# A change to a kernel

A Trainium2 kernel in raw Bass. Each change is traced through the code before it is run; then its result is given, and at the end why.

## The inputs

From the reference program:

~~~python
D_MODEL = 1024
BATCH = 1
SEQ = 256
DEPTH = 2
N_A = DEPTH // 2
N_B = DEPTH - N_A
D_FF = 2816
LRU_WIDTH = D_MODEL
LRU_BLOCKS = 4
LRU_BW = LRU_WIDTH // LRU_BLOCKS
CONV_W = 4
LRU_C = 8.0
N_HEADS = 16
HEAD_DIM = 64
D_ATTN = N_HEADS * HEAD_DIM
Q_BLOCK = 128
EPS = 1e-6
GRID_W = 64
CTX_LEN = 256
FOUR_GROUPS = 4
FOUR_GC = D_MODEL // 8
FOUR_WIDTH = FOUR_GROUPS * FOUR_GC
NA_HEADS = 8
NA_HEAD_DIM = D_MODEL // 16
NA_WIDTH = NA_HEADS * NA_HEAD_DIM
NA_WIN_ROWS = 8
NA_WIN_COLS = 16
POOL_SIZES = (2, 4, 8, 16)
POOL_GC = D_MODEL // len(POOL_SIZES)
MLP_HIDDEN = 4 * D_MODEL
N_MOD = 6
RMS_EPS = 1e-6
N_EVEN = (DEPTH + 1) // 2
N_ODD = DEPTH // 2
_drawn_inputs = setup_inputs
def setup_inputs(seed=0):
    out = dict(first_inputs(seed))
    for name, value in second_inputs(seed + 1).items():
        if name != "x":
            out[name + "_2"] = value
    return out
def setup_inputs(seed=0):
    import zlib
    import numpy as np
    out = dict(_drawn_inputs(seed))
    spreads = {}
    factors = {'ffn1_norm': 8.0,
     'mix_norm': 4.568,
     'a_b_r': 8.0,
     'a_b_i': 8.0,
     'kv_norm': 5.112,
     'k_norm': 8.0,
     'q_norm': 8.0,
     'ffn2_norm': 8.0,
     'norm1_g_2': 7.466,
     'norm2_g_2': 14.7,
     'q_norm_g_2': 24.853,
     'k_norm_g_2': 8.0,
     'rpb_2': 64.0,
     'pool_scale_2': 28.168}
    for name, (base, spread) in spreads.items():
        noise = np.random.default_rng([zlib.crc32(name.encode()), seed]).standard_normal(out[name].shape)
        drawn = base * np.exp(spread * noise) if base else spread * noise
        out[name] = __import__('jax').numpy.asarray(drawn.astype(out[name].dtype))
    for name, factor in factors.items():
        out[name] = (out[name] * factor).astype(out[name].dtype)
    return out
~~~

## The kernel

This version passes the check below. Parts that the changes do not touch are left out, as marked.

~~~python
from contextlib import ExitStack
import numpy as np
from concourse import bass, mybir
F32 = mybir.dt.float32
F32R = mybir.dt.float32r
ALU = mybir.AluOpType
ACT = mybir.ActivationFunctionType
AX_X = mybir.AxisListType.X
P = 128
D = 1024
T = 256
NC = D // P
FF = 2816
FFS = FF // P
MLP = 4096
MLS = MLP // P // 2
# ... lines 17 to 21 left out
UNIT = 1024
RING = 8
AHEAD = 6
LAG = 2
OPS_AT = 4160
GROUPS = [(0, 0), (0, 1), (0, 4), (0, 5), (0, 2), (0, 3), (0, 6), (0, 7), (0, 8), (0, 9), (0, 10), (0, 11)]
GROUPS += [(1, _n) for _n in range(12)]
HOME = {"ffn0": range(0, 4), "ffn1": range(4, 8), "ffn2": range(8, 13), "ffn3": range(13, 18), "mlp0": range(18, 22),
# ... lines 30 to 54 left out
UNITS = _n
assert UNITS % RING == 0
def unit_at(name, kind, j):
    return AT[name] + ORDER[name].index((kind, j))
# ... lines 59 to 86 left out
CC = {"ident": 0, "ones": 128, "tri": 256, "stick": 384, "colmask": 768}
# ... lines 88 to 94 left out
OPS = {n: i for i, n in enumerate("ffn0 mix0 y ffn1 kv ffn2 mix1 att ffn3 even mixed mlp0 pool mlp1".split())}
ACC = {n: i for i, n in enumerate("ffn0 rec gate wout ffn1 k v ffn2 q wo ffn3 k2 fq2 v2 woe mlp0 pool mlp1".split())}
RD = {n: i for i, n in enumerate("ffn0 rec gate wout ffn1 k v ffn2 wo ffn3 k2 fq2 v2 woe mlp0 pool mlp1".split())}
NORMS = "start ffn0 wout ffn1 ctx ffn2 wo ffn3 woe pool".split()
NRM = {n: i for i, n in enumerate(NORMS)}
NORM_BANK = {n: 0 for n in ("start", "wout", "ctx", "wo", "ffn3", "woe", "pool")}
PE_SUMS = ["ffn3"]
POOL_SUMS = {"ctx": 0}
DVE_SUMS = {n: i for i, n in enumerate(n for n in NORMS if n not in PE_SUMS and n not in POOL_SUMS)}
ROOTS = {n: i for i, n in enumerate(n for n in NORMS if n != "ffn2")}
TS = T + 2
KCOL = 300
POOL_REACH = [1, 2, 4, 8]
CTX_FROM = 10
ATT_PUMP = [AT["wo"] + 4, AT["wo"] + 6] + [AT["ffn3"] + _g for _g in range(6)]
# ... lines 110 to 122 stand in the diff
        self.params_in = sem("params_in")
        self.consts_in = sem("consts_in")
        self.mixer_consts_in = sem("mixer_consts_in")
# ... lines 126 to 133 left out
        self.unit_used = sem("unit_used")
        self.operand_hi = sem("operand_hi")
        self.operand_ready = sem("operand_ready")
        self.acc_ready = sem("acc_ready")
# ... lines 138 to 145 left out
        self.up_ready = sem("up_ready")
        self.up_scaled = sem("up_scaled")
        self.up_copied = sem("up_copied")
# ... lines 149 to 158 stand in the diff
        self.shift_hi = sem("shift_hi")
        self.shift_lo = sem("shift_lo")
        self.hid_f32 = sem("hid_f32")
        self.first_down = sem("first_down")
        self.hid_hi_ready = sem("hid_hi_ready")
        self.hid_ready = sem("hid_ready")
# ... lines 165 to 262 left out
def build(nc, stream, x_in, ctx_in, small, consts, late, poolmat, tab, out):
    with ExitStack() as es:
        def sb(name, cols, dt=F32):
            return es.enter_context(nc.sbuf_tensor(name, [P, cols], dt))
        raw = sb("raw", RING * UNIT)
        w_hi = sb("w_hi", RING * UNIT, F32R)
        w_lo = sb("w_lo", RING * UNIT, F32R)
        x_t = sb("x", NC * T)
        hid_hi_t = sb("hid_hi", 2 * 512, F32R)
        hid_lo_t = sb("hid_lo", 2 * 512, F32R)
        u_t = sb("u", OPS_AT + NC * 2 * T, F32R)
        rstd = sb("rstd", T)
        nrm = sb("nrm", 1024)
        prm = sb("prm", NSMALL)
        cst = sb("cst", NCONST)
        mod_t = sb("mod", 2 * NMOD * NC * 2)
        tiny = sb("tiny", NC * len(TY))
# ... lines 280 to 286 stand in the diff
        u_all = u_t[:, 0:4 * NC * T].rearrange("p (k t) -> p k t", k=NC)
        u_both, u_hi = u_all[:, :, 0:2 * T], u_all[:, :, T:3 * T]
        u_hif = u_t[:, 0:4 * NC * T].bitcast(F32).rearrange("p (k t) -> p k t", k=NC)[:, :, T:3 * T]
        m_ops = u_t[:, 0:OPS_AT].rearrange("p (k t) -> p k t", k=NC)
        m_hi, m_lo = m_ops[:, :, 0:TS], m_ops[:, :, TS + 2:2 * TS + 2]
# ... lines 292 to 300 stand in the diff
        hid_lo = hid_lo_t[:, :].rearrange("p (s t) -> p s t", s=2)
        hid_hif = hid_hi_t[:, :].bitcast(F32).rearrange("p (s t) -> p s t", s=2)
        ff_hi = hid_hi_t[:, :].rearrange("p (s t) -> p s t", s=4)
# ... lines 304 to 307 left out
        whole = [buf5[:, 0:UNIT], buf5[:, UNIT:2 * UNIT]]
# ... lines 309 to 322 left out
        ident, ones, tri = (cst[:, CC[n]:CC[n] + P] for n in ("ident", "ones", "tri"))
# ... lines 324 to 331 left out
        def part(l, n, k=None, c=0):
            if k is None:
                return mod[:, l, NC * n:NC * (n + 1), c]
            return mod[:, l, NC * n + k, c:c + 1]
# ... lines 336 to 339 left out
        def half(b):
            return slice(b * 512, (b + 1) * 512)
        def bank2(b):
            return psum[:, b, :].rearrange("p (k t) -> p k t", k=2)
        def over2(row):
            return row.unsqueeze(1).broadcast_to([P, 2, T])
        def sem(name):
            return es.enter_context(nc.semaphore(name))
        S = Signals(sem)
        raw_landed = [sem(f"raw_landed{n}") for n in range(RING // 2)]
# ... lines 350 to 352 left out
        def _(sp):
            sp.dma_start(prm[:, :], small).then_inc(S.params_in, 16)
            def load(pair, src, i=0):
                slot = pair % (RING // 2)
                sp.dma_start(raw[:, 2 * slot * UNIT:2 * (slot + 1) * UNIT], src).then_inc(raw_landed[slot], 16)
            for pair in range(RING // 2):
# ... lines 359 to 362 left out
                if pair == 1:
                    sp.dma_start(cst[:, 0:CC["tri"]], consts[:, 0:CC["tri"]]).then_inc(S.consts_in, 16)
            with sp.Fori(1, UNITS // RING) as i:
                for slot in range(RING // 2):
                    sp.wait_ge(S.lo_ready, RING * i + 2 * slot + 2 - RING)
# ... lines 368 to 370 left out
        def _(pool):
            gp = nc.gpsimd
            def sum_squares(n):
                m = POOL_SUMS[NORMS[n]]
                for b in range(1, 4):
# ... lines 376 to 379 left out
                    gp.tensor_tensor(a, a, buf[4][:, half(b)], ALU.add).then_inc(S.pool_sum, 1)
# ... lines 381 to 401 left out
            for n, name in enumerate(NORMS):
                if name == "ffn0":
                    sum_groups("ffn0")
# ... lines 405 to 407 left out
                    sum_groups("ffn1")
                if name == "woe":
                    sum_groups("ffn2")
                    sum_groups("ffn3")
                    pool.wait_ge(S.acc_ready, 4 * ACC["ffn3"] + 4)
# ... lines 413 to 419 left out
                    sum_groups("mlp0")
                if name in POOL_SUMS:
                    sum_squares(n)
            sum_groups("mlp1")
        @block.scalar
        def _(act):
            sc = nc.scalar
            nxt = [0]
            def split_hi(c):
# ... lines 429 to 431 left out
                act.wait_ge(raw_landed[slot // 2], 16 * (c // RING + 1))
                before = [n for n in range(c - RING, -1, -RING) if n not in MOD_UNIT and n not in WHOLE]
                if before:
                    act.wait_ge(S.unit_used, SPLIT[before[0]] + 1)
                u = slice(slot * UNIT, (slot + 1) * UNIT)
                sc.activation(w_hi[:, u], raw[:, u], ACT.Copy).then_inc(S.hi_ready, 1)
# ... lines 438 to 451 left out
            def square(n, src, b):
                if b == 0 and n:
                    act.wait_ge(S.ms_psum, n)
                sc.activation(buf[4][:, half(b)], src[:, half(b)], ACT.Square).then_inc(S.sq_ready, 1)
# ... lines 456 to 474 left out
                root(name)
            def normed_operand(n, shift):
                for k in range(NC):
# ... lines 478 to 483 stand in the diff
                    if j >= PLAIN:
                        act.wait_ge(S.up_ready, h0 + j + 1)
                        sc.activation(low_sums, psum[:, UP_BANK[j]:UP_BANK[j] + 2, 0:T], ACT.Copy).then_inc(S.up_copied, 1)
                    act.wait_ge(S.up_scaled, h0 + j + 1)
                    sc.activation(sil, t2[:, 0:T], ACT.Silu).then_inc(S.gated, 1)
                    pump_one(ahead)
                    act.wait_ge(S.hid_f32, h0 + j + 1)
                    sc.activation(ff_hi[:, j % 4, :], h32[:, 0:T], ACT.Copy).then_inc(S.hid_hi_ready, 1)
                for j in range(FFS - 2):
                    hidden(j, unit_at(name, "down", j) if j >= 2 else 0)
                    pump_to(c0 + RING + j if j < 2 else unit_at(name, "down", j))
                    if name == "ffn2" and CTX_FROM <= j < CTX_FROM + NC:
# ... lines 496 to 514 left out
            def sqrelu(name):
                c0, h0, m = AT[name], STEPS[name], int(name == "mlp1")
                assert nxt[0] == c0 + AHEAD + 2
                last = min(end_of(name) + 4, UNITS)
                def pumped(j):
                    return min(unit_at(name, "up", j + 1) + 1 + RING + int(MODS_AT[name][j + 1] > 0), last - 1 - 2 * (j == MLS - 2)) if j + 1 < MLS else last - 1
                def relu(j):
                    act.wait_ge(S.up_scaled, h0 + j + 1)
# ... lines 523 to 527 left out
                def copy_sums(j):
                    act.wait_ge(S.up_ready, h0 + j + 1)
                    bank = 4 + 2 * (j % 2)
                    sc.activation(mlp_sums, psum[:, bank:bank + 2, T:2 * T], ACT.Copy).then_inc(S.up_copied, 1)
                def hi(j):
                    act.wait_ge(S.hid_f32, h0 + j + 1)
                    if j == 2:
                        act.wait_ge(S.first_down, m + 1)
                    sc.activation(hid_hi[:, j % 2, :], h32, ACT.Copy).then_inc(S.hid_hi_ready, 1)
# ... lines 537 to 545 stand in the diff
                pump_to(c0 + RING - 1)
                relu(2)
                hi(1)
                pump_to(c0 + 9)
                hi(2)
                pump_to(pumped(2))
                for j in range(3, MLS):
# ... lines 553 to 562 stand in the diff
                            both_hi(k)
                    if name == "mlp0" and j == 8:
                        sc.activation(ps_hi, part(1, 0).unsqueeze(2).broadcast_to([P, NC, 2]), ACT.Copy)\
                          .then_inc(S.pool_shift_hi, 1)
# ... lines 567 to 590 left out
            act.wait_ge(S.mod_summed, HOME["ffn0"][-1] + 1)
# ... lines 592 to 602 left out
            def r_gate(n):
# ... lines 604 to 606 left out
                for k in (2 * n, 2 * n + 1):
                    sc.activation(r[:, k, :], bank2(n)[:, k % 2, :], ACT.Tanh, bias=ty("brh", k), scale=0.5).then_inc(S.r_read, 1)
            def i_gate(n):
                act.wait_ge(S.i_ready, n + 1)
                for k in (2 * n, 2 * n + 1):
                    sc.activation(ig[:, k, :], bank2(n)[:, k % 2, :], ACT.Tanh, bias=ty("bih", k), scale=0.5).then_inc(S.i_read, 1)
            def r_tanh(n):
                if n == 0:
                    act.wait_ge(S.ms_psum, NRM["ffn0"] + 1)
# ... lines 616 to 622 left out
            def mult_root(b):
                act.wait_ge(S.lru_m2, b + 1)
                sc.activation(buf[4][:, half(b)], buf[4][:, half(b)], ACT.Sqrt).then_inc(S.lru_sqrt, 1)
            def gelu(b):
                act.wait_ge(S.acc_read, 4 * RD["gate"] + b + 1)
                sc.activation(buf[1][:, half(b)], buf[1][:, half(b)], ACT.Gelu_apprx_tanh).then_inc(S.gelu_done, 1)
# ... lines 629 to 778 left out
            for m in range(4):
                act.wait_ge(S.k2_turned, m + 1)
                sc.activation(buf[1][:, half(m)], psum[:, 4 + m, :], ACT.Identity, scale=col("kg2")).then_inc(S.k2_out, 1)
            pump_to(AT["v2"] + 2)
            for tt in range(2):
                act.wait_ge(S.acc_ready, 4 * ACC["fq2"] + tt + 1)
                sc.activation(buf[4][:, half(tt)], psum[:, tt, :], ACT.Copy).then_inc(S.f_out, 1)
# ... lines 786 to 792 left out
            def mixed_hi(g):
# ... lines 794 to 796 left out
                sc.activation(hid_hi[:, g % 2, 0:T], psum[:, 6, 0:T], ACT.Copy).then_inc(S.mixed_hi, 1)
            def four_hi(g):
                act.wait_ge(S.dft3, g + 1)
                sc.activation(u_hi[:, g, 0:T], psum[:, 7, 0:T], ACT.Copy).then_inc(S.operand_hi, 1)
            dft1_out(0)
            pump_to(AT["woe"])
            for b in range(2):
                act.wait_ge(S.acc_read, 4 * RD["fq2"] + 2 * b + 2)
                sc.activation(buf[0][:, half(b)], buf[0][:, half(2 + b)], ACT.Square).then_inc(S.q2_sq, 1)
# ... lines 806 to 821 left out
            for b in range(2):
                sc.activation(buf[0][:, half(2 + b)], psum[:, 4 + b, :], ACT.Identity, scale=col("qg2")).then_inc(S.q2_out, 1)
# ... lines 824 to 829 left out
            def na_turn(i):
# ... lines 831 to 835 left out
                sc.activation(dst, psum[:, 6, :].rearrange("p (k q) -> p k q", k=4), ACT.Copy).then_inc(S.na_tout, 1)
            def na_hi(m):
                act.wait_ge(S.na_o, m + 1)
                sc.activation(u_hi[:, 4 + m, 0:T], bank2(7)[:, m % 2, :], ACT.Copy).then_inc(S.operand_hi, 1)
            na_exp(0)
            na_exp(1)
            for kt in range(2):
                act.wait_ge(S.acc_ready, 4 * ACC["v2"] + kt + 1)
                sc.activation(buf[3][:, half(kt)], psum[:, kt, :], ACT.Copy).then_inc(S.v2_out, 1)
# ... lines 845 to 855 left out
            pump_to(AT["mlp0"] + AHEAD - 1)
            act.wait_ge(S.acc_ready, 4 * ACC["woe"] + 1)
            shift_operand(0)
# ... lines 859 to 866 stand in the diff
            sc.preload_act_table_set("sqrt_and_others")
            act.wait_ge(S.mod_biased, 1)
            pump_to(AT["mlp1"] + 3)
            for b in range(4):
                mlp_hi("mlp0", "H1", b)
                if b == 0:
                    shift_operand(1)
                sc.activation(buf[4][:, half(b)], x_t[:, half(b)], ACT.Square).then_inc(S.tok_sq, 1)
            pump_to(AT["mlp1"] + 4)
            for h in range(2):
                act.wait_ge(S.shift_rows, h + 1)
                sc.activation(buf[1][:, half(h)], psum[:, 2 + h, :], ACT.Copy).then_inc(S.shift_copied, 1)
# ... lines 879 to 889 left out
            for b in range(4):
                act.wait_ge(S.acc_read, 4 * RD["mlp1"] + b + 1)
                act.dma_start(out[:, half(b)], x_t[:, half(b)]).then_inc(S.out_done, 16)
        @block.vector
        def _(dve):
# ... lines 895 to 901 left out
            def split_lo(c):
# ... lines 903 to 906 left out
                if c in WHOLE:
                    dve.wait_ge(raw_landed[c % RING // 2], 16 * (c // RING + 1))
# ... lines 909 to 911 left out
                ve.tensor_tensor(w_lo[:, u], raw[:, u], w_hi[:, u].bitcast(F32), ALU.subtract).then_inc(S.lo_ready, 1)
# ... lines 913 to 921 left out
            def modulate(c, g, q):
                dve.wait_ge(raw_landed[(c % RING) // 2], 16 * (c // RING + 1))
# ... lines 924 to 937 left out
                first = macs[0]
                if ctx:
                    mac_done(accumulate(ctx_acc[n], w[0], 2 * q, 1))
                dve.wait_ge(S.mod_mac, first)
                ins = accumulate(acc, w[1], 2 * q + 1, 0)
                if ctx:
                    mac_done(ins)
                    dve.wait_ge(S.mod_mac, first + 1)
# ... lines 946 to 1062 left out
            def swiglu(name):
                c0, h0 = AT[name], STEPS[name]
                def hidden(j, between=0):
                    dve.wait_ge(S.up_ready, h0 + j + 1)
                    b, both = UP_BANK[j], t2.rearrange("p (k t) -> p k t", k=2)
                    if j < PLAIN:
                        ve.tensor_tensor(both, bank2(b), over2(rstd[:, :]), ALU.mult).then_inc(S.up_scaled, 1)
                    else:
# ... lines 1071 to 1074 left out
                        ve.tensor_tensor(both, both, over2(rstd[:, :]), ALU.mult).then_inc(S.up_scaled, 1)
                    pump_one(between)
                    dve.wait_ge(S.gated, h0 + j + 1)
                    ve.tensor_tensor(h32[:, 0:T], sil, t2[:, T:2 * T], ALU.mult).then_inc(S.hid_f32, 1)
                    pump_one(between)
                    dve.wait_ge(S.hid_hi_ready, h0 + j + 1)
                    ve.tensor_tensor(ff_lo[:, j % 4, :], h32[:, 0:T], ff_hif[:, j % 4, :], ALU.subtract)\
                      .then_inc(S.hid_ready, 1)
# ... lines 1083 to 1091 left out
            def context_operand(k):
# ... lines 1093 to 1096 left out
                if k:
                    dve.wait_ge(S.ctx_hi, k)
                    ve.scalar_tensor_tensor(u_lo(k - 1, T), cx[:, k - 1, :], part(0, 0, k - 1, 1),
                                            u_hif[:, k - 1, T:2 * T], ALU.add, ALU.subtract).then_inc(S.ctx_lo, 1)
            def add_bias(l, at, end, c=0):
                link(ve.tensor_tensor(mod[:, l, at:end, c], mod[:, l, at:end, c],
                                      prm[:, COL["bmod"] + 48 * l + at:COL["bmod"] + 48 * l + end], ALU.add))
            def modulation_in(last):
                dve.wait_ge(S.mod_in, 16 * (last + 1))
            def scale_gain(dst, l, n, gain, c=0):
                link(ve.scalar_tensor_tensor(ty(dst, n=NC), part(l, n, c=c), 1.0, col(gain, n=NC), ALU.add, ALU.mult))
            def sqrelu(name):
                c0, h0, m = AT[name], STEPS[name], int(name == "mlp1")
                gain = "H2" if m else "G2"
                assert nxt[0] == c0 + (AHEAD + 2 if name == "mlp0" else AHEAD)
                last = min(end_of(name) + 4, UNITS)
                def pumped(j):
                    return min(unit_at(name, "up", j + 1) + 1 + RING, last - 1 - 2 * (j == MLS - 2)) if j + 1 < MLS else last - 1
                def scaled(j, dst, shift, bank):
                    dve.wait_ge(S.up_ready, h0 + j + 1)
                    ve.tensor_copy(ty(shift, n=2).unsqueeze(2), psum[:, bank:bank + 2, T:T + 1])
                    ve.tensor_tensor(dst.rearrange("p (k t) -> p k t", k=2), psum[:, bank:bank + 2, 0:T],
                                     over2(rstd[:, :]), ALU.mult).then_inc(S.up_scaled, 1)
                def added(j):
                    bank = 4 + 2 * (j % 2)
                    dve.wait_ge(S.up_copied, 4 * (FFS - PLAIN) + m * (MLS - WIDE) + j - WIDE + 1)
                    ve.tensor_tensor(t2.rearrange("p (k t) -> p k t", k=2), psum[:, bank:bank + 2, 0:T], mlp_sums, ALU.add)\
                      .then_inc(S.up_scaled, 1)
                def squared(j):
                    if j in (1, 2):
                        dve.wait_ge(S.hid_ready, h0 + j)
# ... lines 1128 to 1131 left out
                    else:
                        dve.wait_ge(S.up_scaled, h0 + j + 1)
                        ve.scalar_tensor_tensor(h32, t2, 0.0, t2, ALU.max, ALU.mult).then_inc(S.hid_f32, 1)
                def low(j):
                    dve.wait_ge(S.hid_hi_ready, h0 + j + 1)
                    ve.tensor_tensor(hid_lo[:, j % 2, :], h32, hid_hif[:, j % 2, :], ALU.subtract).then_inc(S.hid_ready, 1)
                v = ck(buf[3])
                def both_full(k):
                    ve.scalar_tensor_tensor(v[:, k, :], x[:, k, :], ty(gain, k), rstd[:, :], ALU.mult, ALU.mult).then_inc(S.both_full, 1)
                def both_lo(k):
# ... lines 1142 to 1150 stand in the diff
                pump_to(c0 + AHEAD)
                low(0)
                scaled(2, third, "s_third", 2)
                pump_to(c0 + RING - 1)
                squared(1)
                pump_to(c0 + RING)
# ... lines 1157 to 1159 left out
                pump_to(c0 + 2 + RING)
                low(2)
                pump_to(pumped(2))
                for j in range(3, MLS):
# ... lines 1164 to 1167 left out
                    if 3 < j < MLS - 2:
                        pump_one(pumped(j))
                    squared(j)
                    if 3 < j < MLS - 2:
                        pump_one(pumped(j))
                    low(j)
                    if 3 < j < 8:
                        for k in (2 * j - 8, 2 * j - 7):
                            both_lo(k)
# ... lines 1177 to 1189 stand in the diff
            link(ve.tensor_tensor(ty("negabs", n=NC), ty("relu", n=NC), ty("q", n=NC), ALU.add))
            ve.tensor_scalar(ty("negabs", n=NC), ty("negabs", n=NC), -1.0, None, ALU.mult).then_inc(S.lam_abs, 1)
            ve.tensor_scalar(ty("brh", n=NC), col("br", n=NC), 0.5, None, ALU.mult).then_inc(S.lam_ready, 1)
# ... lines 1193 to 1195 left out
            gain_operand_lo("ffn0", "ffn1_0", 0, 4)
            pump_to(1)
            gain_operand_lo("ffn0", "ffn1_0", 4)
# ... lines 1199 to 1215 left out
            def xc_lo(b):
                dve.wait_ge(S.xc_hi, b + 1)
                ve.tensor_tensor(u_lo(slice(2 * b, 2 * b + 2), T), xc[:, 2 * b:2 * b + 2, :],
                                 u_hif[:, 2 * b:2 * b + 2, T:2 * T], ALU.subtract).then_inc(S.xc_lo, 1)
# ... lines 1220 to 1258 left out
            def y_lo(b):
                dve.wait_ge(S.operand_hi, NC * OPS["y"] + 2 * b + 2)
                ve.tensor_tensor(u_lo(slice(2 * b, 2 * b + 2)), ck(buf[1])[:, 2 * b:2 * b + 2, :],
                                 u_hif[:, 2 * b:2 * b + 2, 0:T], ALU.subtract).then_inc(S.operand_ready, 4 if b == 1 else 2)
# ... lines 1263 to 1521 left out
            for kt in range(2, 4):
                acc_ready("v2", kt)
                ve.tensor_copy(buf[3][:, half(kt)], psum[:, kt, :]).then_inc(S.acc_read, 2)
# ... lines 1525 to 1588 left out
            mlp_operand("mlp1", "H2", 0)
            pool_x(1)
            scale_z(3)
            mlp_operand("mlp1", "H2", 1)
            pool_x(2)
            mlp_operand("mlp1", "H2", 2)
            pool_x(3)
            add_squares("pool", 0)
            add_squares("pool", 1)
            mlp_operand("mlp1", "H2", 3)
            add_squares("pool", 2)
            add_squares("pool", 3)
# ... lines 1601 to 1608 stand in the diff
            te = nc.tensor
            def unit_ready(c, i=0):
                pe.wait_ge(S.lo_ready, RING * i + c + 1)
# ... lines 1612 to 1615 left out
            def norm_sum(name):
# ... lines 1617 to 1628 left out
                if n == 0:
                    pe.wait_ge(S.consts_in, 16)
# ... lines 1631 to 1634 left out
            def product(dst, c, at, hi, lo, first, last, begins=None):
# ... lines 1636 to 1638 left out
                if done:
                    ins.then_inc(S.unit_used, done)
# ... lines 1641 to 1644 left out
            def all_k(c, i, dst, w=T):
                unit_ready(c, i)
                for k in range(NC):
                    hi, lo = (u_hi[:, k, 0:T], u_lo(k)) if w == T else (m_hi[:, k, 0:w], m_lo[:, k, 0:w])
                    ins = product(dst, c, k * P, hi, lo, k == 0, k == NC - 1)
                return ins
            def by_chunk(c, op, dsts, done, w=T, shared=True, between=None):
                unit_ready(c + len(dsts) - 1)
                for k in range(NC):
                    operand(op, k)
                    hi, lo = (u_hi[:, k, 0:T], u_lo(k)) if w == T else (m_hi[:, k, 0:w], m_lo[:, k, 0:w])
                    for s in range(len(dsts)):
                        ins = product(dsts[s], c + s, k * P, hi, lo,
                                      k == 0 and (s % 2 == 0 or not shared), k == NC - 1,
                                      begins=int(k == (NC - 1 if s else 2 if between else 0)))
# ... lines 1660 to 1664 left out
            def one_k(c, i, hi, lo, b0, first, last, free=None):
                unit_ready(c, i)
                for n in range(NC):
                    if free and n % 2 == 0:
                        free(n // 2)
                    ins = product(bank2(b0 + n // 2)[:, n % 2, :], c, n * P, hi, lo, first and n % 2 == 0, last)
                    if last and n % 2:
                        ins.then_inc(S.acc_ready, 1)
                return ins
# ... lines 1674 to 1680 left out
            def diagonal_block(c, n, b0, t0, done, begins=None):
                if n % 2 == 0:
                    unit_ready(c)
                for kk in range(2):
                    for mo in range(2):
                        k = 2 * n + kk
                        ins = product(bank2(b0 + n)[:, mo, :], c, ((n % 2) * 4 + kk * 2 + mo) * P,
                                      u_hi[:, k, t0:t0 + T], u_lo(k, t0), kk == 0 and mo == 0, kk == 1,
                                      begins=None if begins is None else begins * (kk == 0 and mo == 0))
                ins.then_inc(done, 1)
            def up(c, i, j, bank, h0):
                if not isinstance(j, int) or j > 2:
                    pe.wait_ge(S.up_scaled, h0 + j - 1)
                all_k(c, i, bank2(bank)[:, 0, :])
                all_k(c + 1, i, bank2(bank)[:, 1, :]).then_inc(S.up_ready, 1)
            def wide_hi(c, i, bank, both=u_both):
                at = (c % RING) * UNIT
                pe.wait_ge(S.hi_ready, (RING - 2) * i + SPLIT[c])
                for k in range(NC):
                    ins = te.matmul(bank2(bank), w_hi[:, at + k * P:at + (k + 1) * P], both[:, k, :], start=k == 0, stop=False,
                                    skip_group_check=True)
                    if k == 0:
                        first = ins
                return first
            def wide_lo(c, i, bank, at_half=1, hi=u_hi):
                at = (c % RING) * UNIT
                unit_ready(c, i)
                for k in range(NC):
                    ins = te.matmul(bank2(bank)[:, at_half, :], w_lo[:, at + k * P:at + (k + 1) * P], hi[:, k, 0:T], start=False,
                                    stop=k == NC - 1, skip_group_check=True)
                    if k == 0:
                        first = ins
                return first, ins
            def wide_up(c, i, j, bank, h0, a0):
                if not isinstance(j, int) or j > PLAIN + 1:
                    pe.wait_ge(S.up_added, a0 + j - PLAIN - 1)
                else:
                    pe.wait_ge(S.up_scaled, h0 + j - 1)
                wide_hi(c, i, bank).then_inc(S.unit_used, 1)
                wide_hi(c + 1, i, bank + 1)
                wide_lo(c, i, bank)
                first, last = wide_lo(c + 1, i, bank + 1)
# ... lines 1723 to 1728 stand in the diff
                    pe.wait_ge(S.hid_ready, h0 + j + 1)
                    one_k(c, i, ff_hi[:, slot, :], ff_lo[:, slot, :], 0, first, last)
                first = [bank2(UP_BANK[j])[:, n, :] for j in range(2) for n in range(2)]
                if name == "ffn0":
                    by_chunk(c0, name, first[:1], S.up_ready)
                    all_k(c0 + 1, 0, first[1]).then_inc(S.up_ready, 1)
                    up(c0 + 2, 0, 1, UP_BANK[1], h0)
                else:
                    by_chunk(c0, name, first, S.up_ready)
                norm_sum(norm)
                free()
                up(unit_at(name, "up", 2), 0, 2, UP_BANK[2], h0)
                up(unit_at(name, "up", 3), 0, 2, UP_BANK[3], h0)
# ... lines 1742 to 1754 left out
            def sqrelu(name, norm, between=None):
                c0, h0, m = AT[name], STEPS[name], int(name == "mlp1")
                def up_pair(j):
                    c, bank = unit_at(name, "up", j), 4 + 2 * (j % 2) if j != 2 else 2
                    if j > 2:
                        pe.wait_ge(S.up_scaled, h0 + max(j - 1, 3))
                    if j >= WIDE:
                        if j == WIDE:
                            pe.wait_ge(S.both_lo, NC * (m + 1))
                        wide_hi(c, 0, bank, m_both).then_inc(S.unit_used, 1)
                        wide_hi(c + 1, 0, bank + 1, m_both)
                        wide_lo(c, 0, bank, 0, m_both)
                        began, done = wide_lo(c + 1, 0, bank + 1, 0, m_both)
                        began.then_inc(S.unit_used, 1)
                        done.then_inc(S.up_ready, 1)
                        begun[0] = c + 1
# ... lines 1771 to 1818 stand in the diff
                pe.wait_ge(S.shift_lo, 1 if name == "mlp0" else 2)
                by_chunk(c0, name, [psum[:, 4 + n, 0:TS] for n in range(3)], S.up_ready, TS, False, between)
                norm_sum(norm)
                all_k(c0 + 3, 0, psum[:, 7, 0:TS], w=TS).then_inc(S.up_ready, 1)
                up_pair(2)
# ... lines 1824 to 1836 stand in the diff
            def gate_chunk(k, done):
                unit_ready(GATE_UNITS[k])
                for n in range(NC):
                    ins = product(bank2(4 + n // 2)[:, n % 2, :], GATE_UNITS[k], n * P, u_hi[:, k, 0:T], u_lo(k),
                                  k == 0 and n % 2 == 0, k == NC - 1, begins=done * (n == 0))
# ... lines 1842 to 1881 left out
            def token_product(dst, c, at, k, tt, first, last, t0=0):
                w, t = slice((c % RING) * UNIT + at, (c % RING) * UNIT + at + 512), slice(t0 + tt * P, t0 + (tt + 1) * P)
                ins = te.matmul(dst, u_hi[:, k, t], w_hi[:, w], start=first, stop=False)
                if begun[0] != c:
                    ins.then_inc(S.unit_used, 1)
# ... lines 1887 to 1901 left out
            def scale_columns():
                pe.wait_ge(S.kv_scale, 1)
                for m, src in enumerate((rstd[:, 0:P], rstd[:, P:T], ms[:, 0:P], ms[:, P:T])):
                    ins = te.matmul(psum[:, 7, KCOL + 2 * m:KCOL + 2 * m + 2], src, ident[:, 0:2], start=m == 0, stop=True,
                                    skip_group_check=True)
# ... lines 1907 to 1963 left out
            def sums_after(g):
# ... lines 1965 to 1972 left out
                te.matmul(psum[:, 5, 0:T].rearrange("p (h c) -> p h c", h=2), tri, s[:, :, T:STICK], start=True, stop=True,
                          skip_group_check=True).then_inc(S.cum_ready, 1)
# ... lines 1975 to 2211 left out
            def pool_shift(g):
                for kk in range(2):
                    k = 2 * g + kk
                    hi, lo = (u[:, k, 0:1].broadcast_to([P, P]) for u in (ps_hi, ps_lo))
# ... lines 2216 to 2220 left out
            def token_sums():
                pe.wait_ge(S.tok_ssq, 1)
                for qt in range(2):
                    ins = te.matmul(psum[:, 0, 2 * qt:2 * qt + 2], buf[4][:, qt * P:(qt + 1) * P], ones[:, 0:2], start=qt == 0, stop=True,
                                    skip_group_check=True)
                ins.then_inc(S.tok_psum, 1)
            def pool_tokens(g):
# ... lines 2228 to 2231 left out
                for mo in range(2):
                    for qt in range(2):
                        lo, hi = (P - reach, T) if qt else (0, P + reach)
# ... lines 2235 to 2251 left out
def weight_stream(w):
# ... lines 2253 to 2259 left out
    def halves(m):
# ... lines 2261 to 2314 left out
def shape_constants():
# ... lines 2316 to 2335 left out
    for g in range(4):
        w = 2 << g
        lo, hi = np.clip(t - w // 2, 0, T), np.clip(t + w - w // 2, 0, T)
# ... lines 2339 to 2370 left out
~~~

## The check

Each version is built for the chip and then run in the instruction-level simulator with its race detector on. The run must end, and the outputs must be finite and agree with the reference within bounds. A version can fail by a data race, a semaphore race, a deadlock, NaN or inf, wrong values, a read of memory that it has not written, or a refusal by the build. The simulator fills memory that was never written with NaN and refuses most reads of bytes that still belong to an earlier tile.

## Change 1, to the kernel above

~~~diff
--- before.py
+++ after.py
@@ -110,13 +110,15 @@
 ATT_LO = [AT["wo"] + _n for _n in (2, 2, 3, 5, 7, 9, 11, 13)]
 PLAIN = 4
 WIDE = 9
-TOKENS = MLS - 2
+TOKENS = MLS - 1
 UP_BANK = [4, 5, 7, 6] + [4 + 2 * (_j % 2) for _j in range(PLAIN, FFS)]
 NA_PUMP = [AT["woe"] + _n for _n in (4, 5, 6, 7, 8, 9, 9, 10)]
 GATE_UNITS = [AT["gates"] + _n for _n in (0, 1, 2, 4, 8, 9, 10, 11)]
 R_UNITS = [AT["gates"] + _n for _n in (3, 6)]
 I_UNITS = [AT["gates"] + _n for _n in (5, 7)]
 FFN_AT = {f"ffn{_n}": _n for _n in range(4)}
+TURN_ORDER = (0, 2, 1, 3)
+TURN_AT = {"mlp0": 0, "mlp1": 1}
 STEPS = {"ffn0": 0, "ffn1": FFS, "ffn2": 2 * FFS, "ffn3": 3 * FFS, "mlp0": 4 * FFS, "mlp1": 4 * FFS + MLS}
 class Signals:
     def __init__(self, sem):
@@ -149,10 +151,10 @@
         self.both_full = sem("both_full")
         self.both_hi = sem("both_hi")
         self.both_lo = sem("both_lo")
-        self.ident_ready = sem("ident_ready")
         self.tok_sums = sem("tok_sums")
-        self.sums_hi = sem("sums_hi")
-        self.sums_lo = sem("sums_lo")
+        self.sums_copied = sem("sums_copied")
+        self.turned = sem("turned")
+        self.turned_added = sem("turned_added")
         self.up_added = sem("up_added")
         self.gated = sem("gated")
         self.relu_done = sem("relu_done")
@@ -280,7 +282,6 @@
         buf = [sb(f"buf{n}", 2048) for n in range(5)]
         buf5 = sb("buf5", NC * (T + CONV - 1))
         mod_row = sb("mod_row", 512)
-        ident_r = sb("ident_r", P, F32R)
         pool_sh = sb("pool_sh", 4 * NC, F32R)
         psum = es.enter_context(nc.psum_tensor("psum", [P, 8, 512], F32))
         x = x_t[:, :].rearrange("p (k t) -> p k t", k=NC)
@@ -292,9 +293,8 @@
         m_hif = u_t[:, 0:OPS_AT].bitcast(F32).rearrange("p (k t) -> p k t", k=NC)[:, :, 0:TS]
         m_both = u_t[:, OPS_AT:].rearrange("p (k t) -> p k t", k=NC)
         m_bothf = u_t[:, OPS_AT:].bitcast(F32).rearrange("p (k t) -> p k t", k=NC)
-        sums = u_t[:, 0:8 * 512].rearrange("p (k t) -> p k t", k=8)
-        sum_hi, sum_lo = sums[:, 0:4, :], sums[:, 4:8, :]
-        sum_hif = u_t[:, 0:4 * 512].bitcast(F32).rearrange("p (k t) -> p k t", k=4)
+        tok_home = {"ffn0": buf[2][:, :].rearrange("p (k t) -> p k t", k=4), "ffn1": buf[2][:, :].rearrange("p (k t) -> p k t", k=4), "ffn2": buf[3][:, :].rearrange("p (k t) -> p k t", k=4), "ffn3": buf[2][:, :].rearrange("p (k t) -> p k t", k=4),
+                    "mlp0": buf[1][:, :].rearrange("p (k t) -> p k t", k=4), "mlp1": buf[1][:, :].rearrange("p (k t) -> p k t", k=4)}
         ps_hi, ps_lo = (pool_sh[:, 2 * NC * n:2 * NC * (n + 1)].rearrange("p (k t) -> p k t", k=NC) for n in range(2))
         ps_hif = pool_sh[:, 0:2 * NC].bitcast(F32).rearrange("p (k t) -> p k t", k=NC)
         hid_hi = hid_hi_t[:, :].rearrange("p (s t) -> p s t", s=2)
@@ -478,6 +478,10 @@
                     act.wait_ge(S.full_ready, NC * n + k + 1)
                     sc.activation(u_hi[:, k, 0:T], ck(buf[3])[:, k, :], ACT.Identity, bias=shift(k))\
                       .then_inc(S.operand_hi, 1)
+            def copy_tokens(name, i):
+                b = TURN_ORDER[i]
+                act.wait_ge(S.tok_sums, 4 * TURN_AT[name] + i + 1)
+                sc.activation(tok_home[name][:, b, :], psum[:, b, :], ACT.Copy).then_inc(S.sums_copied, 1)
             def swiglu(name):
                 c0, h0 = AT[name], STEPS[name]
                 def hidden(j, ahead=0):
@@ -537,9 +541,6 @@
                 def both_hi(k):
                     act.wait_ge(S.both_full, NC * m + k + 1)
                     sc.activation(m_both[:, k, 0:T], ck(buf[3])[:, k, :], ACT.Identity, bias=part(m, 3, k)).then_inc(S.both_hi, 1)
-                def token_sums_hi(b):
-                    act.wait_ge(S.tok_sums, 4 * m + b + 1)
-                    sc.activation(sum_hi[:, b, :], psum[:, b, :], ACT.Copy).then_inc(S.sums_hi, 1)
                 relu(0)
                 relu(1)
                 hi(0)
@@ -553,10 +554,12 @@
                     (relu if j < WIDE else copy_sums)(j)
                     if j < MLS - 2:
                         pump_one(pumped(j))
+                    if j == MLS - 1:
+                        copy_tokens(name, 0)
                     hi(j)
-                    if j == MLS - 2:
-                        for b in range(4):
-                            token_sums_hi(b)
+                    if j == MLS - 1:
+                        for i in range(1, 4):
+                            copy_tokens(name, i)
                     pump_to(pumped(j))
                     if j < 7:
                         for k in (2 * j - 6, 2 * j - 5):
@@ -859,8 +862,6 @@
             for b in range(4):
                 mlp_operand("woe", "G2", b)
             pump_to(AT["mlp0"] + AHEAD + 1)
-            act.wait_ge(S.consts_in, 16)
-            sc.activation(ident_r[:, :], ident, ACT.Copy).then_inc(S.ident_ready, 1)
             root("woe")
             sqrelu("mlp0")
             pump_to(AT["mlp1"] + 2)
@@ -1142,9 +1143,6 @@
                     dve.wait_ge(S.both_hi, NC * m + k + 1)
                     ve.scalar_tensor_tensor(m_both[:, k, T:2 * T], v[:, k, :], part(m, 3, k), m_bothf[:, k, 0:T], ALU.add, ALU.subtract)\
                       .then_inc(S.both_lo, 1)
-                def token_sums_lo(b):
-                    dve.wait_ge(S.sums_hi, 4 * m + b + 1)
-                    ve.tensor_tensor(sum_lo[:, b, :], psum[:, b, :], sum_hif[:, b, :], ALU.subtract).then_inc(S.sums_lo, 1)
                 scaled(0, t2, "s", 4)
                 scaled(1, t_one, "s_one", 6)
                 squared(0)
@@ -1177,13 +1175,21 @@
                     if j < 7:
                         for k in (2 * j - 6, 2 * j - 5):
                             both_full(k)
-                    if j == MLS - 2:
+                    if j == MLS - 1:
+                        if m:
+                            modulation_in(HOME["mlp1"][-1])
+                            add_bias(1, 40, 48)
                         for b in range(4):
-                            token_sums_lo(b)
+                            dve.wait_ge(S.turned, 4 * TURN_AT[name] + b + 1)
+                            for k in (2 * b, 2 * b + 1):
+                                ins = ve.scalar_tensor_tensor(x[:, k, :], bank2(4 + b)[:, k % 2, :], part(m, 5, k), x[:, k, :],
+                                                              ALU.mult, ALU.add)
+                            ins.then_inc(S.turned_added, 1)
                     pump_to(pumped(j))
                     if name == "mlp0" and j == 9:
                         dve.wait_ge(S.pool_shift_hi, 1)
                         ve.tensor_tensor(ps_lo, part(1, 0).unsqueeze(2).broadcast_to([P, NC, 2]), ps_hif, ALU.subtract).then_inc(S.pool_shift_lo, 1)
+                dve.wait_ge(S.turned_added, 4 * TURN_AT[name] + 4)
             dve.wait_ge(S.params_in, 16)
             link(ve.tensor_scalar(ty("relu", n=NC), col("lam", n=NC), -1.0, 0.0, ALU.mult, ALU.max))
             link(ve.tensor_scalar(ty("q", n=NC), col("lam", n=NC), 0.0, None, ALU.max))
@@ -1601,8 +1607,6 @@
             pump_to(AT["mlp1"] + 5)
             rms("pool")
             sqrelu("mlp1")
-            modulation_in(HOME["mlp1"][-1])
-            add_bias(1, 40, 48)
             update_x("mlp1", lambda k: part(1, 5, k))
         @block.tensor
         def _(pe):
@@ -1723,6 +1727,26 @@
                 first.then_inc(S.unit_used, 1)
                 last.then_inc(S.up_ready, 1)
                 begun[0] = c + 1
+            def token_products(b, c, hi, lo, first, last, begins):
+                w = slice((c % RING) * UNIT + (b % 2) * 512, (c % RING) * UNIT + (b % 2 + 1) * 512)
+                t = slice((b // 2) * P, (b // 2 + 1) * P)
+                ins = te.matmul(psum[:, b, :], hi[:, t], w_hi[:, w], start=first, stop=False, skip_group_check=True)
+                if begins:
+                    ins.then_inc(S.unit_used, 1)
+                te.matmul(psum[:, b, :], lo[:, t], w_hi[:, w], start=False, stop=False, skip_group_check=True)
+                return te.matmul(psum[:, b, :], hi[:, t], w_lo[:, w], start=False, stop=last, skip_group_check=True)
+            def turn_tokens(name, evacuated, count):
+                for n in range(NC):
+                    if n % 4 == 0:
+                        pe.wait_ge(S.sums_copied, 4 * TURN_AT[name] + 2 + n // 2)
+                        pe.wait_ge(evacuated, count - 1 + n // 4)
+                    for tt in range(2):
+                        ins = te.transpose(psum[:, 4 + n // 2, (n % 2) * T + tt * P:(n % 2) * T + (tt + 1) * P],
+                                           tok_home[name][:, 2 * tt + n // 4, (n % 4) * P:(n % 4 + 1) * P], ident)
+                    if n % 2:
+                        ins.then_inc(S.turned, 1)
+            def turned_read(name):
+                pe.wait_ge(S.turned_added, 4 * TURN_AT[name] + 4)
             def swiglu(name, norm, free=lambda: None):
                 c0, h0, a0 = AT[name], STEPS[name], FFN_AT[name] * (FFS - PLAIN)
                 def down(j, slot, c, i=0, first=False, last=False):
@@ -1771,48 +1795,30 @@
                         return
                     all_k(c, 0, psum[:, bank, 0:TS], w=TS)
                     all_k(c + 1, 0, psum[:, bank + 1, 0:TS], w=TS).then_inc(S.up_ready, 1)
-                def token_products(c, n, par, b, first, last, begins):
-                    tt, w = b // 2, slice((c % RING) * UNIT + (b % 2) * 512, (c % RING) * UNIT + (b % 2 + 1) * 512)
-                    t = slice(n * T + tt * P, n * T + (tt + 1) * P)
-                    ins = te.matmul(psum[:, b, :], hid_hi[:, par, t], w_hi[:, w], start=first, stop=False, skip_group_check=True)
-                    if begins:
-                        ins.then_inc(S.unit_used, 1)
-                    te.matmul(psum[:, b, :], hid_lo[:, par, t], w_hi[:, w], start=False, stop=False, skip_group_check=True)
-                    return te.matmul(psum[:, b, :], hid_hi[:, par, t], w_lo[:, w], start=False, stop=last, skip_group_check=True)
                 def down_tokens(j):
                     c, par = unit_at(name, "down", j), j % 2
                     pe.wait_ge(S.hid_ready, h0 + j + 1)
+                    halves = [(hid_hi[:, par, n * T:(n + 1) * T], hid_lo[:, par, n * T:(n + 1) * T]) for n in range(2)]
                     if j < TOKENS - 1:
                         for n in range(2):
                             unit_ready(c + n)
                             for b in range(4):
                                 if j == 0 and n == 0:
                                     third_read(b)
-                                ins = token_products(c + n, n, par, b, j == 0 and n == 0, False, b == 0)
+                                ins = token_products(b, c + n, *halves[n], j == 0 and n == 0, False, b == 0)
                         if j == 0:
                             ins.then_inc(S.first_down, 1)
                     else:
                         unit_ready(c + 1)
-                        for b in range(4):
-                            token_products(c, 0, par, b, False, False, b == 0)
-                            token_products(c + 1, 1, par, b, False, True, b == 3).then_inc(S.tok_sums, 1)
+                        for b in TURN_ORDER:
+                            token_products(b, c, *halves[0], False, False, b == 0)
+                            token_products(b, c + 1, *halves[1], False, True, b == 3).then_inc(S.tok_sums, 1)
                     begun[0] = c + 1
-                def down(j, first=False, last=False):
-                    c, par = unit_at(name, "down", j), j % 2
-                    pe.wait_ge(S.hid_ready, h0 + j + 1)
+                def down_last():
+                    c, par = unit_at(name, "down", MLS - 1), (MLS - 1) % 2
+                    pe.wait_ge(S.hid_ready, h0 + MLS)
                     for n in range(2):
-                        one_k(c + n, 0, hid_hi[:, par, n * T:(n + 1) * T], hid_lo[:, par, n * T:(n + 1) * T], 0,
-                              first and n == 0, last and n == 1, sums_read if first and n == 0 else None)
-                def sums_read(b):
-                    pe.wait_ge(S.sums_lo, 4 * m + b + 1)
-                def turn_sums():
-                    pe.wait_ge(S.ident_ready, 1)
-                    for half in (sum_hi, sum_lo):
-                        for n in range(NC):
-                            for tt in range(2):
-                                te.matmul(bank2(n // 2)[:, n % 2, tt * P:(tt + 1) * P],
-                                          half[:, 2 * tt + n // 4, (n % 4) * P:(n % 4 + 1) * P], ident_r[:, :], start=False, stop=False,
-                                          skip_group_check=True)
+                        one_k(c + n, 0, hid_hi[:, par, n * T:(n + 1) * T], hid_lo[:, par, n * T:(n + 1) * T], 0, n == 0, n == 1)
                 def third_read(b):
                     if b == 2:
                         pe.wait_ge(S.up_scaled, h0 + 3)
@@ -1824,13 +1830,12 @@
                 pe.wait_ge(S.ms_ready, NRM[norm] + 1)
                 down_tokens(0)
                 down_tokens(1)
-                for j in range(3, MLS - 1):
+                for j in range(3, MLS):
                     up_pair(j)
                     down_tokens(j - 1)
-                up_pair(MLS - 1)
-                down(TOKENS, first=True)
-                turn_sums()
-                down(MLS - 1, last=True)
+                turn_tokens(name, S.up_scaled, h0 + MLS)
+                down_last()
+                turned_read(name)
             swiglu("ffn0", "start")
             project("rec", "mix0", 0, lambda b: read("ffn0", b), hooks={2: lambda: norm_sum("ffn0")})
             pe.wait_ge(S.ms_ready, NRM["ffn0"] + 1)
~~~

### Trace

1. The diff, hunk by hunk.
 - Constants: `TOKENS` 14 to 15 (`MLS` is 4096//128//2 = 16). New `TURN_ORDER`, `TURN_AT`.
 - Semaphores: `ident_ready`, `sums_hi`, `sums_lo` go; `sums_copied`, `turned`, `turned_added` come.
 - SBUF: `ident_r` goes, and so do the `sums` views of `u_t`. `tok_home` views `buf[1]` for both MLPs.
 - ACT: `copy_tokens` moves banks 0, 2, 1, 3 into `tok_home` at j = 15. The `ident_r` copy goes.
 - DVE: `token_sums_lo` goes. At j = 15 it adds banks 4..7 times `part(m, 5, k)` into `x`. Final wait on `turned_added`. The last modulation bias moves inside for mlp1.
 - PE: shared `token_products`, `turn_tokens`, `turned_read`, `down_last`; the loop covers j = 3..15.

2. Do the new names pair up? Nothing printed still uses `ident_r`, `sum_hi` or `sums_lo`. `down_tokens` calls `token_products(b, c + n, *halves[n], first, last, b == 0)`, which matches `(b, c, hi, lo, first, last, begins)`. Each half is 256 columns, and `t` is `(b // 2) * P` onward, at most 256. Only the mlp entries of `tok_home` are used. Each is 4 x 512 = 2048 columns, exactly one `buf`. SBUF shrinks.

3. PE loop by hand. `down_tokens(0)`, `(1)`, then j = 3 runs `up_pair(3)`, `down_tokens(2)`; j = 9 runs the wide pair and `down_tokens(8)`; j = 15 runs `up_pair(15)` in banks 6, 7 and `down_tokens(14)`. With `TOKENS - 1` = 14, the last call takes the else branch and gives `tok_sums` four increments, as banks 0, 2, 1, 3 close. `down_last` then does chunk 15. Every chunk is taken once. Is the weight layout of chunk 14 still right? Token form uses `w_hi` columns `(b % 2) * 512` onward as output columns with the hidden index on partitions; `one_k` uses columns `n * P` as the same output columns. One layout serves both.

4. Does `unit_used` survive the reordering? In the last token call, `b == 0` is first in `TURN_ORDER`, so it marks the previous unit finished. The increment on `c + 1` is at `b == 3`, on its first matmul, after every read of unit c; matmuls complete in program order by the Trainium skill's TensorE page. `begun[0] = c + 1` follows, and `one_k` continues through `product`. One increment per unit remains.

5. Is ACT's evacuation ordered? For m = 0, `copy_tokens(name, i)` waits `tok_sums >= i + 1` and reads bank 0, 2, 1, 3; mlp1 uses 5..8. Each bank has had its closing product by then, while PE writes another bank. `down_last` restarts banks 0..3 with `first` true. PE has passed `sums_copied >= 4 * TURN_AT + 4` at n = 4 before that, so all four reads are complete. Closed by that wait.

6. The transposes. At n = 0 PE waits `sums_copied >= 2` and `up_scaled >= h0 + 15`. n = 0..3 read `tok_home` rows 0 and 2 (`2 * tt + n // 4`), exactly the two copied first, and write banks 4, 5. Pair 14 used banks 4, 5; `added(14)` waits ACT's `up_copied` and then raises `up_scaled`, so both readers are done. At n = 4 it waits 4 copies and `h0 + 16`, covering banks 6, 7 of pair 15. Destination columns `(n % 2) * 256 + tt * 128` fill the 512 of a bank. Input, identity and output are all fp32. A start that clears the bank's bits hurts nothing, because nothing accumulates there.

7. Is `ident` loaded, now that ACT's `consts_in` wait has gone? PE itself waits `consts_in >= 16` at its first `norm_sum`, long before. The load covers `cst[:, 0:256]`, which includes `ident`.

8. DVE adds. `turned` rises at n = 1, 3, 5, 7. For b, DVE waits `4 * TURN_AT + b + 1` and reads bank 4 + b halves k = 2b, 2b + 1, which are n = 2b, 2b + 1. PE is then in a later bank or in banks 0..3. Each instruction has one PSUM tensor and one SBUF tensor, which is legal. PE's next work waits in `turned_read` for all four adds, so banks 4..7 are not overwritten early.

9. Same-engine hazard: `update_x` reads `x` that DVE has just written, and the VectorE page says the drain does not protect this. `dve.wait_ge(S.turned_added, 4 * TURN_AT[name] + 4)` closes the function. The increment sits on the last instruction per bank; by the strict FIFO queue it covers the k before it. The result is x + m5 * tokens + m5 * last chunk, equal to the former single scaling.

10. Is `part(m, 5)` ready? For l = 0, part 5 is groups (0, 10), (0, 11), indices 10 and 11, home ffn2. For l = 1 they are the last two, 22 and 23, and `modulation_in` plus linked `add_bias(1, 40, 48)` precede the adds. Could this earlier wait hang? The work needs the mlp1 modulation units pumped by DVE and Pool's `sum_groups("mlp1")`. That Pool call follows its norm loop and does not appear to need the turned result. The exact unit placement is in omitted lines. The l = 0 bias line is omitted as well.

11. Cycle check at j = 15. `pump_to(AHEAD + 1)` followed by the assert `nxt == c0 + AHEAD + 2` shows that the target is included. For mlp1, if the last six units are up 15, down 14, down 15, `pumped(14)` is at most `last - 3` = end - 3, the second unit of down 14. Thus `unit_ready(c + 1)` of `down_tokens(14)` can pass before DVE blocks on `turned`. ACT: `copy_sums(15)`, copy 0, `hi(15)`, copies 1..3, pump. Copy 0 needs only `down_tokens(14)`, hence `hid_ready` h0 + 15 from the preceding trip. DVE does `added`, `squared`, `low(15)` before waiting `turned`, so `hi(15)` gets `hid_f32`. PE gives `turned` before `down_last`, which alone needs the last units that DVE splits afterwards. For mlp0, `pumped(14)` reaches at most end + 1, whose predecessor end - 7 is released when up 15 begins. No cycle appears.

12. Can `hi(15)` overwrite hidden slot 1 while PE reads it? Slot 1 belonged to `down_tokens(13)`. `hi(15)` follows `squared(15)` and `up_ready` of pair 15, issued after `down_tokens(13)`, and matmuls complete in order. `down_tokens(14)` uses slot 0.

13. Is `buf[1]` free? In mlp0 its earlier contents are keys (`k2_out`), used by attention. The later `shift_copied` write follows PE's `shift_rows`, after the transposes. In mlp1 the shift rows of `buf[1]` belong to pooling, whose `pool_x` calls on DVE precede `sqrelu("mlp1")`. ACT's first copy comes before `hi(15)`, so a scratch view such as `mlp_sums`, `t2` or `h32` inside `buf[1]` would collide. Those definitions are left out, and nothing printed places them there.

14. Does the early change of `x` disturb another reader? In `sqrelu`, `both_full` reads `x` for j up to 6 on the same DVE queue. ACT's `tok_sq` reads of `x` come after mlp0 and before mlp1's adds through the norm chain. ACT's output DMA waits `acc_read` of mlp1, behind `update_x`.

15. Weighing: every printed count, bank and slot agrees. The riskiest access is the restart of banks 0..3 and the transposes into banks 4..7, closed by `sums_copied`, `up_scaled` and `turned_read`. Residual risk lies in the hidden scratch placement and modulation timing. The forecast is a pass.

Verdict before the run: it passes the check (chance of passing: 82 in 100).

### Result

The version passed the check. It also gave the right result on a Trainium2 chip.

## Why change 1 passed

A near version failed with a data race:

~~~text
RaceCondition: Single-core race (core 0)
READ(x) without proper synchronization with prior op WRITE(x) which is DVE instruction #1741, but this READ is only synchronized with DVE instructions through #1740.
Prior Instruction I-6615 : DVE TensorScalarPtr wait:S[turned]>=5 out=[dt.float32@x_set:[[2048, 128], [1, 256]]] in=[dt.float32@psum_set+2048:[[4096, 128], [1, 256]], dt.float32@mod_set+136:[[192, 128], [48, 1]], dt.float32@x_set:[[2048, 128], [1, 256]]] op0=AluOpType.mult reverse0=False op1=AluOpType.add reverse1=False apply_transpose=False is_tensor_scalar_addr=False is_scalar_tensor_tensor=True is_tensor_tensor_scan=False negate_second_output=False 
[cut]
~~~

From that version to this one:

~~~diff
--- before.py
+++ after.py
@@ -1190,4 +1190,5 @@
                         dve.wait_ge(S.pool_shift_hi, 1)
                         ve.tensor_tensor(ps_lo, part(1, 0).unsqueeze(2).broadcast_to([P, NC, 2]), ps_hif, ALU.subtract).then_inc(S.pool_shift_lo, 1)
+                dve.wait_ge(S.turned_added, 4 * TURN_AT[name] + 4)
             dve.wait_ge(S.params_in, 16)
             link(ve.tensor_scalar(ty("relu", n=NC), col("lam", n=NC), -1.0, 0.0, ALU.mult, ALU.max))
~~~

The riskiest spot is `x`. At j = `MLS - 1` DVE runs eight `scalar_tensor_tensor` adds into `x[:, k, :]`, then `update_x` adds the last chunk to the same tiles. The Trainium skill's VectorE page says a same-engine read after a write is not made safe by the drain.

The near version shows it. The reported write waits `S[turned]>=5`, reads PSUM at +2048 (bank 4), takes modulation at +136 and writes `x` from its start: the mlp1 add for b = 0, k = 0. The message cuts off the reader; likely it is `update_x("mlp1", ...)`.

PE does not supply the order. `down_last()` raises `acc_ready` inside `one_k`, and `turned_read(name)` comes after it, so an accumulator can be ready with nothing proving the adds complete.

The added line, `dve.wait_ge(S.turned_added, 4 * TURN_AT[name] + 4)`, waits for 4 in mlp0 and 8 in mlp1. Each `turned_added` increment is on the second add of its pair, and the queue is strict FIFO, so the first add is covered too. The rule comes from the skill page and the message. The PSUM handoffs close separately through `sums_copied`, `up_scaled` and `turned_read`.

The trace in hindsight. The forecast was right. Step 9 decided it: it named the unprotected same-engine read of `x` and the line that closes it, which the near run confirms. Recounted: `turn_tokens` waits `sums_copied` at 2 and 4 for mlp0, 6 and 8 for mlp1; the transposes fill 512 columns of each of banks 4 to 7; `pumped(14)` is at most `last - 3`. Steps 10, 11 and 13 leaned on left-out lines: modulation unit placement and the mlp0 bias, the order of the last six units, and where `t2`, `h32` and `mlp_sums` live. The pass settles these for the simulator, and the chip's right result agrees.

To carry over. When a change adds an earlier in-place update of a buffer that a later instruction on the same Vector queue reads, look for a wait that covers the new update's completion, or an explicit drain, before that read; here the later product's ready signal did not cover it.
